# A change to a kernel

A Trainium2 kernel in raw Bass. Each change is traced through the code before it is run; then its result is given, and at the end why.

## The inputs

From the reference program:

~~~python
D_MODEL = 1024
BATCH = 1
SEQ = 1024
DEPTH = 1
CTX_LEN = 256
GRID_W = 64
N_MOD = 6
EPS = 1e-6
GLA_HEADS = 4
GLA_DK = 64
GLA_DV = 128
GLA_LR = 16
GLA_TAU = 16.0
GLA_CHUNK = 64
ML_HEADS = 4
ML_DH = 128
ML_CHUNK = 64
CONV_K = 3
N_GROUPS = 4
EXP_PER_GROUP = 8
N_EXPERTS = N_GROUPS * EXP_PER_GROUP
TOP_K = 2
D_EXPERT = 512
MOE_BLOCK = 128
GLA_QK_W = GLA_HEADS * GLA_DK
GLA_V_W = GLA_HEADS * GLA_DV
ML_W = ML_HEADS * ML_DH
MIX_W = GLA_V_W + ML_W
IN_SPLITS = (GLA_QK_W, GLA_QK_W, GLA_V_W, GLA_V_W, 2 * GLA_LR, 2 * ML_W, ML_W, ML_W, 2 * ML_HEADS, 2 * ML_HEADS)
IN_W = sum(IN_SPLITS)
MIX_WIDTH = 512
N_BRANCH = 4
MLA_HEADS = 8
QK_NOPE = 64
QK_ROPE = 32
V_HEAD = 64
Q_LORA = 384
KV_LORA = 256
ROPE_THETA = 10000.0
Q_BLOCK = 128
POOL_WINDOWS = (2, 4, 8, 16)
POOL_GROUP = MIX_WIDTH // 4
SSD_HEADS = 8
SSD_HEADDIM = 64
SSD_GROUPS = 2
SSD_STATE = 64
SSD_CHUNK = 128
CONV_WIDTH = 4
SSD_XBC = SSD_HEADS * SSD_HEADDIM + 2 * SSD_GROUPS * SSD_STATE
LRU_BLOCKS = 8
def setup_inputs(seed=0):
    out = dict(first_inputs(seed))
    for name, value in second_inputs(seed + 1).items():
        if name != "x":
            out[name + "_2"] = value
    return out
def setup_inputs(seed=0):
    import zlib
    import numpy as np
    out = dict(_drawn_inputs(seed))
    spreads = {}
    factors = {'ml_conv_b': 8.0,
     'ml_i_b': 8.0,
     'ml_norm_g': 3.014,
     'router_group_b': 3.49,
     'router_expert_b': 4.253,
     'q_norm_2': 8.0,
     'kv_norm_2': 8.0,
     'ssd_conv_b_2': 48.168,
     'ssd_d_2': 39.336,
     'lru_conv_b_2': 12.986,
     'lru_b_a_2': 200.0,
     'lru_b_i_2': 64.0,
     'g_ple_2': 200.0,
     'pool_scale_2': 5.961,
     'ssd_dt_bias_2': 64.0,
     'ssd_a_log_2': 8.0,
     'ssd_norm_2': 8.0,
     'lru_w_a_2': 2.925,
     'g_mlp_2': 3.628}
    for name, (base, spread) in spreads.items():
        noise = np.random.default_rng([zlib.crc32(name.encode()), seed]).standard_normal(out[name].shape)
        drawn = base * np.exp(spread * noise) if base else spread * noise
        out[name] = __import__('jax').numpy.asarray(drawn.astype(out[name].dtype))
    for name, factor in factors.items():
        out[name] = (out[name] * factor).astype(out[name].dtype)
    return out
~~~

## The kernel

This version passes the check below. Parts that the changes do not touch are left out, as marked.

~~~python
import math
from contextlib import ExitStack
import numpy as np
import concourse.bass as bass
from concourse import mybir
F32 = mybir.dt.float32
I32 = mybir.dt.int32
F32R = mybir.dt.float32r
U32 = mybir.dt.uint32
ALU = mybir.AluOpType
ACT = mybir.ActivationFunctionType
AX = mybir.AxisListType
P = 128
D = 1024
KD = D // P
SEQ, CTX = 1024, 256
# ... lines 17 to 27 left out
class Stage:
# ... lines 29 to 32 left out
    def __exit__(self, *a):
        if self.used and a[0] is None:
# ... lines 35 to 53 left out
def chunks_of(total, step=BANK):
    return [(a, min(step, total - a)) for a in range(0, total, step)]
# ... lines 56 to 101 left out
class Head:
    NT, SLABS, RING = 2 * KD, 4, 3
    PIECES = [(0, BANK), (BANK, BANK), (2 * BANK, CTX)]
    def __init__(self, nc, s, q, A, C, hh, hl, banks):
# ... lines 106 to 114 left out
        (self.c_in, self.silu, self.used, self.squared, self.gathered, self.summed, self.meant, self.rooted, self.inverted, self.scaled, self.own, self.made,
         self.high) = (s.sem("h_" + n) for n in (
             "c_in", "silu", "used", "squared", "gathered", "summed", "meant", "rooted", "inverted", "scaled", "own", "made", "high"))
        self.moved, self.turned = s.sem("h_moved"), s.sem("h_turned")
# ... lines 119 to 132 left out
    def scalar(self, act):
        S = self.nc.scalar
# ... lines 135 to 146 left out
        for n in range(self.SLABS):
            act.wait_ge(self.used, 2 * n + 2)
            S.activation(self.rows[:, n * BANK:(n + 1) * BANK], self.slab[n][0:2, :], ACT.Copy).then_inc(self.moved, 1)
        for i, (a, m) in enumerate(self.PIECES):
            for k in range(KD):
                n = i * KD + k
                act.wait_ge(self.made, n + 1)
                S.activation(self.h[0][:, k, a:a + m], self.y[n % 4][:, 0:m], ACT.Copy).then_inc(self.high, 1)
    def tensor(self, pe):
# ... lines 156 to 167 left out
        for n in range(self.NT):
            if n % 4 == 0:
                pe.wait_ge(self.moved, n // 4 + 1)
            mm = self.nc.tensor.transpose(self.pm[:, 2 * n:2 * n + 2], self.rows[:, n * P:(n + 1) * P], self.C["ident"][0:2, 0:2])
        mm.then_inc(self.turned, 1)
    def vector(self, dve):
# ... lines 174 to 203 left out
        for i, (a, m) in enumerate(self.PIECES):
            for k in range(KD):
# ... lines 206 to 212 left out
                V.tensor_scalar(y[:, BANK - m if i == 0 else 0:BANK if i == 0 else m], self.x[:, k, a:a + m], gain[:, 1, k:k + 1], shift[:, 0, k:k + 1], ALU.mult, ALU.add).then_inc(self.made, 1)
# ... lines 214 to 228 left out
class Inputs:
    def __init__(self, nc, s, A, R, hh, hl, banks):
# ... lines 231 to 236 left out
        self.filled, self.begun, self.taken, self.rounded, self.turned, self.placed = (
            s.sem("z_" + n) for n in ("filled", "begun", "taken", "rounded", "turned", "placed"))
        self.w_in, self.split, self.used, self.stored = s.sems("w_in", 2), s.sems("split", 2), s.sems("used", 2), s.sems("z_stored", 3)
        self.made = self.moved = 0
        self.first = len(self.pieces) - sum(map(sum, MEMORY_FILLS))
        self.bank = [i % 3 if i < self.first else i % 2 for i in range(len(self.pieces))]
# ... lines 243 to 269 left out
    def multiply(self, pe, count=1):
        for i in range(self.made, min(self.made + count, len(self.pieces))):
            n, a, m, last = self.pieces[i]
            j = n % 2
            pe.wait_ge(self.split[j], n // 2 + 1)
            earlier = [x for x in range(i) if self.bank[x] == self.bank[i]]
            if earlier:
                pe.wait_ge(self.taken, earlier[-1] + 1)
            if n == 0:
                self.head.ready(pe, i)
            out = self.banks[self.bank[i]][:, 0:m]
            for k in range(KD):
                part = slice(k * P, (k + 1) * P)
                mm = product3(self.nc, out, (self.high[j][:, part], self.low[j][:, part]), (self.h[0][:, k, a:a + m], self.h[1][:, k, a:a + m]), k == 0, k == KD - 1)
            mm.then_inc(self.used[j] if last else self.begun, 1)
            self.made += 1
    def rest(self, i):
        return self.A["ada_w"][Head.SLABS + i // 4][:, i % 4 * D:(i % 4 + 1) * D]
    def modulate(self, dve, count):
        for i in range(self.quarters, min(self.quarters + count, N_REST)):
# ... lines 290 to 301 left out
    def reduce(self, pe, out, count):
        for s in range(self.sums, min(self.sums + count, N_REST // 4)):
# ... lines 304 to 312 left out
    def arrived(self, eng, i):
# ... lines 314 to 316 left out
        else:
            eng.wait_ge(self.begun, sum(not p[3] for p in self.pieces[:i + 1]))
    def take(self, act, count, to=None):
        S = self.nc.scalar
        for i in range(self.moved, min(self.moved + count, len(self.pieces))):
            n, a, m, last = self.pieces[i]
            src = self.banks[self.bank[i]][:, 0:m]
            self.arrived(act, i)
            if i in self.slot:
                use = [x for x in self.slot if self.slot[x] == self.slot[i] and x < i]
                if use and max(use) in self.rows:
                    act.wait_ge(self.turned, self.rows.index(max(use)) + 1)
                if use and max(use) in self.out:
                    act.wait_ge(self.stored[self.slot[i]], 16 * sum(x in self.out for x in use))
                S.activation(self.ob[self.slot[i]][:, 0:m], src, ACT.Copy).then_inc(self.taken, 1)
            else:
                dst = to(n, a, m)
                for x, (d, lo, hi) in enumerate(dst):
                    ins = S.activation(d, src[:, lo:hi] if len(d.shape) == 2 else src[:, lo:hi].rearrange("p (r c) -> p r c", c=GRID_W), ACT.Copy)
                ins.then_inc(self.taken, 1)
            self.moved += 1
# ... lines 338 to 360 left out
class Embedding:
    UNITS = 2 * KD
    def __init__(self, nc, s, A, R, Z, hs, mem):
        self.nc, self.A, self.R, self.Z, self.mem, self.raw = nc, A, R, Z, mem, mem.emb_raw
        self.high, self.low = ([hs[:, x, k, 0:D] for k in range(4)] for x in range(2))
        self.arrived, self.rounded, self.split, self.made, self.taken = (s.sem("e_" + n) for n in ("arrived", "rounded", "split", "made", "taken"))
        self.stored = s.sems("e_stored", 3)
        self.multiplied = self.moved = 0
    def gpsimd(self, pool):
        A, g = self.A, self.nc.gpsimd
        parts = [A["pT"][:, 0, :], A["pT"][:, 1, :], *(A["w_ple"][4 * x:4 * x + 4, :, D:D + 2 * P].rearrange("n p c -> p n c") for x in range(2))]
        pool.wait_ge(self.mem.start, 2)
        for i, part in enumerate(parts):
# ... lines 374 to 376 left out
            pool.dma_start(raw if i < 2 else raw.rearrange("p (n c) -> p n c", n=4), part).then_inc(self.arrived, 16)
# ... lines 378 to 383 left out
    def multiply(self, pe, count):
        for m in range(self.multiplied, min(self.multiplied + count, self.UNITS)):
            n, c = divmod(m, 2)
            if m == 0:
                pe.wait_ge(self.split, 4)
                pe.wait_ge(self.Z.taken, len(self.Z.pieces))
            if m >= 2:
                pe.wait_ge(self.taken, m - 1)
            cut = slice(c * BANK, (c + 1) * BANK)
            for k in range(2):
                w = slice((n % 4 * 2 + k) * P, (n % 4 * 2 + k + 1) * P)
                x = 2 + n // 4
                mm = product3(self.nc, self.Z.banks[m % 2][:], (self.high[x][:, w], self.low[x][:, w]), (self.high[k][:, cut], self.low[k][:, cut]), k == 0, k == 1)
            mm.then_inc(self.made, 1)
            self.multiplied += 1
    def take(self, act, count):
        for m in range(self.moved, min(self.moved + count, self.UNITS)):
            n, c = divmod(m, 2)
            j = m % 3
            if m < 3:
                act.wait_ge(self.Z.stored[j], 16 * sum(self.Z.slot[i] == j for i in self.Z.out))
            else:
                act.wait_ge(self.stored[j], 16 * (m // 3))
            act.wait_ge(self.made, m + 1)
            self.nc.scalar.activation(self.Z.ob[j][:], self.Z.banks[m % 2][:], ACT.Copy).then_inc(self.taken, 1)
            act.wait_ge(self.taken, m + 1)
            act.dma_start(self.R["pw"][n][:, c * BANK:(c + 1) * BANK], self.Z.ob[j][:]).then_inc(self.stored[j], 16)
            self.moved += 1
# ... lines 412 to 464 left out
class Linear:
# ... lines 466 to 544 left out
        S, u = self.nc.scalar, self.u
# ... lines 546 to 550 left out
        S, g, u, f = self.nc.scalar, self.g, self.u, self.f
# ... lines 552 to 570 left out
    def step_tensor(self, pe, n, fills):
# ... lines 572 to 587 left out
        self.Z.multiply(pe, fills[0])
# ... lines 589 to 603 left out
        self.Z.multiply(pe, fills[1])
# ... lines 605 to 649 left out
class Memory:
    W = ML_D + 1
    def __init__(self, nc, s, q, A, R, Z, banks, C, earlier):
        self.nc, self.A, self.R, self.Z, self.C, self.earlier = nc, A, R, Z, C, earlier
# ... lines 654 to 658 left out
        with Stage(nc, q.name + "a") as t:
            self.ig, self.fg, self.t, self.unit = (t.sb(n, [64, TOT]) for n in ("ig", "fg", "t", "unit"))
# ... lines 661 to 683 left out
    def gates_vector(self, dve):
        V, st = self.nc.vector, Steps(dve, self.own)
        ig, fg, t, unit = self.ig, self.fg, self.t, self.unit
# ... lines 687 to 690 left out
        st.then(V.memset(unit[:], 1.0))
# ... lines 692 to 699 left out
        for d in range(2):
            for r, c, first in seg[d]:
                st.then(V.tensor_tensor_scan(out=t[r, c], data0=unit[r, c], data1=fg[r, c],
                                             initial=0.0 if first is None else t[r, 0:1], op0=ALU.mult, op1=ALU.add))
# ... lines 704 to 706 left out
        for d in range(2):
            for r, c, first in seg[d]:
                st.then(V.tensor_tensor_scan(out=fg[r, c], data0=ig[r, c], data1=ig[r, c],
                                             initial=0.0 if first is None else fg[r, 0:1], op0=ALU.max, op1=ALU.max))
# ... lines 711 to 718 left out
        S = self.nc.scalar
# ... lines 720 to 725 left out
        S = self.nc.scalar
# ... lines 727 to 743 left out
    def tensor(self, pe, fills):
# ... lines 745 to 750 left out
        for n in range(NCH):
# ... lines 752 to 766 left out
            Z.multiply(pe, fills[n][0])
            self.emb.multiply(pe, EMBED_FILLS[n][0])
# ... lines 769 to 773 left out
            Z.multiply(pe, fills[n][1])
            self.emb.multiply(pe, EMBED_FILLS[n][1])
# ... lines 776 to 789 left out
            Z.multiply(pe, fills[n][2])
            self.emb.multiply(pe, EMBED_FILLS[n][2])
    def scalar(self, act, fills):
        S, Z = self.nc.scalar, self.Z
        for n in range(NCH):
# ... lines 795 to 801 left out
            Z.take(act, fills[n][0] + fills[n][1])
            self.emb.take(act, EMBED_FILLS[n][0] + EMBED_FILLS[n][1])
            if i > 0:
                self.store(act, n - 1)
            Z.take(act, fills[n][2])
            self.emb.take(act, EMBED_FILLS[n][2])
# ... lines 808 to 816 left out
        both = lambda x: x[:, 0:2 * W].rearrange("p (d t) -> p d t", t=W)
# ... lines 818 to 886 left out
def first_scans(nc, A, R, mod, C):
    with Stage(nc, "zs") as s:
# ... lines 889 to 902 left out
        with nc.Block() as block:
# ... lines 904 to 940 left out
            def _(pe):
                head.tensor(pe)
                Z.multiply(pe, 4)
                for n in range(3):
                    lin.gates_tensor(pe, n)
                    Z.multiply(pe, 3)
                for x in range(12):
                    if x == 2:
                        lin.gates_tensor(pe, 3)
                    Z.multiply(pe, 1)
# ... lines 951 to 956 left out
                for x in range(12):
                    Z.multiply(pe, 1)
# ... lines 959 to 965 left out
                Z.multiply(pe, len(Z.pieces))
# ... lines 967 to 969 left out
            def _(act):
                head.scalar(act)
                Z.take(act, 4, lin.place)
                for n in range(2):
                    Z.take(act, 3, lin.place)
                    lin.gates_first(act, n)
                    lin.gates_second(act, n)
                Z.take(act, 3, lin.place)
                for x in range(12):
# ... lines 979 to 985 left out
                    Z.take(act, 1)
# ... lines 987 to 990 left out
                for n in range(NCH):
                    lin.kt_scalar(act, n)
                    Z.take(act, LINEAR_FILLS[n][0], lin.place)
# ... lines 994 to 996 left out
                    Z.take(act, LINEAR_FILLS[n][1], lin.place)
                lin.over(act)
                for x in range(12):
                    Z.take(act, 1)
# ... lines 1001 to 1007 left out
                Z.take(act, len(Z.pieces))
# ... lines 1009 to 1023 left out
class Bridge:
# ... lines 1025 to 1042 left out
        self.hot, self.both, self.cum = s.sb("hot", [P, NCX, 2, NE]), s.sb("both", [P, NCX, NE]), s.sb("cum", [P, NCX, NE])
# ... lines 1044 to 1179 left out
    def tensor(self, pe):
# ... lines 1181 to 1189 left out
        def unit(u):
            pe.wait_ge(self.split, u + 1)
            if u % KD == 0:
                pe.wait_ge(self.left, 4 * (u // KD) + 4)
            if u == 1:
                pe.wait_ge(self.bias_read, 1)
            if u >= self.NB:
                pe.wait_ge(self.x1_done, u - self.NB + 1)
            cut, j = self.half(u // KD), u % self.NW
            for k in range(KD):
                at = slice(k * P, (k + 1) * P)
                mm = product3(self.nc, self.banks[u % self.NB][:], (self.wh[j][:, at], self.wl[j][:, at]), (self.mixh[:, k, cut], self.mixl[:, k, cut]), k == 0, k == KD - 1)
            mm.then_inc(self.used, 1)
# ... lines 1203 to 1215 left out
        def total(c):
# ... lines 1217 to 1237 left out
        def count():
# ... lines 1239 to 1260 left out
        unit(0)
        for u in range(1, 8):
            if u <= 4:
                turn(u + 3)
            unit(u)
            logit(u - 1)
        unit(8)
        spread()
        logit(7)
        unit(9)
        total(0)
        logit(8)
        unit(10)
        logit(9)
        turn_logits(0)
        for u in range(11, 15):
            unit(u)
            logit(u - 1)
            rows(u - 11)
        unit(15)
        logit(14)
        logit(15)
        total(1)
# ... lines 1284 to 1288 left out
        count()
# ... lines 1290 to 1292 left out
        S = self.nc.scalar
# ... lines 1294 to 1662 left out
def experts(nc, A, R, C, B):
    U = 4 * D
    with Stage(nc, "ex") as s:
# ... lines 1666 to 1672 left out
        px, py, pg, pu, pt = s.ps("px", [P, 2 * BANK]), s.ps("py", [P, 2 * BANK]), s.ps("pg"), s.ps("pu"), s.ps("pt")
# ... lines 1674 to 1679 left out
        with nc.Block() as block:
            def count(eng):
                return eng.value_load(pairs[0:1, 0:1], min_val=NE // 2, max_val=NBLK // 2)
            @block.sync
            def _(sp):
                def unit(m, slot, e, part):
                    if not isinstance(m, int) or m >= 3:
                        sp.wait_ge(left, m * 2 - 4)
                    sp.dma_start(raw[slot][:], A["expert_w"][e * 3 + part]).then_inc(raw_in[slot], 16)
                first = sp.value_load(owner[0:1, 1:2], min_val=0, max_val=NE - 1)
                unit(2, 2, first, 0)
                unit(3, 0, 0, 2)
                n = count(sp)
                with sp.Fori(0, n) as i:
                    for j in range(2):
# ... lines 1695 to 1697 left out
                        unit(b * 3 + 4, 1, after, 1)
                        unit(b * 3 + 5, 2, later, 0)
                        unit(b * 3 + 6, 0, after, 2)
            @block.gpsimd
            def _(pool):
# ... lines 1703 to 1715 left out
                n = count(pool)
# ... lines 1717 to 1725 left out
            def _(pe):
# ... lines 1727 to 1731 left out
                def up(u, out, start, j, halves=(0, 1)):
                    for x_ in halves:
# ... lines 1734 to 1746 left out
                n = count(pe)
# ... lines 1748 to 1769 left out
            def _(act):
# ... lines 1771 to 1791 left out
                n = count(act)
# ... lines 1793 to 1818 left out
            def _(dve):
# ... lines 1820 to 1831 left out
                n = count(dve)
# ... lines 1833 to 1890 left out
class Join:
# ... lines 1892 to 2023 left out
        S = self.nc.scalar
# ... lines 2025 to 2052 left out
        weigh(7)
        for t in range(5, NCX):
            square(t)
        root(1)
        for k in range(KD):
            round_(1, k)
    def tensor(self, pe, unit):
        T, C = self.nc.tensor, self.C
        def turn(t):
            pe.wait_ge(self.mixed, t + 1)
            if t >= 2:
                pe.wait_ge(self.added, KD * (t - 1))
            for k in range(KD):
                mm = T.transpose(self.pt[t % 2][k // 4][:, k % 4 * P:(k % 4 + 1) * P], self.y[t % 2][:, k * P:(k + 1) * P], C["ident"][:])
            mm.then_inc(self.turned, 1)
        def sums(t):
            pe.wait_ge(self.squared, t + 1)
            if t == 4:
                pe.wait_ge(self.meant, 1)
            if t == 0:
                pe.wait_ge(self.own, 3)
            for k in range(KD):
                mm = T.matmul(self.ps[:, 2 * t:2 * t + 2], self.sq[t % 2][:, k * P:(k + 1) * P], self.w2[:, k, :], start=k == 0, stop=k == KD - 1)
            mm.then_inc(self.summed, 1)
        def spread(out, c, x):
            for t in range(4 * c, 4 * c + 4):
                T.matmul(out[:, t % 4 * P:(t % 4 + 1) * P], self.v2[:, t, x:x + 1].broadcast_to([P, P]), C["ident"][:], start=True, stop=True).then_inc(self.spread, 1)
        turn(0)
        turn(1)
        for t in range(2, 4):
            sums(t - 2)
            turn(t)
        sums(2)
        sums(3)
        turn(4)
        pe.wait_ge(self.inverted, 1)
        spread(self.pr[0], 0, 1)
        turn(5)
        unit(0)
        turn(6)
        turn(7)
        sums(4)
        sums(5)
        sums(6)
        sums(7)
# ... lines 2098 to 2106 stand in the diff
    def __init__(self, nc, s, A, R, h, banks):
        self.nc, self.R, self.h, self.total, self.banks = nc, R, h, 2 * N_UG, banks
# ... lines 2109 to 2115 stand in the diff
                sp.wait_ge(self.W.split[n % 2], n // 2)
            sp.dma_start(self.W.raw[n % 2][:], self.W.w[n]).then_inc(self.W.w_in[n % 2], 16)
    def fill(self, pool):
        self.nc.gpsimd.memset(self.W.one[:], 1.0).then_inc(self.W.filled, 1)
    def halve(self, pool, n):
        W, g, j = self.W, self.nc.gpsimd, n % 2
        pool.wait_ge(W.filled, 1)
        pool.wait_ge(W.w_in[j], 16 * (n // 2 + 1))
        if n >= 2:
            pool.wait_ge(W.used[j], n // 2)
        g.tensor_tensor(W.high[j][:], W.raw[j][:], W.one[:].broadcast_to([P, D]), ALU.mult).then_inc(W.rounded, 1)
# ... lines 2127 to 2139 stand in the diff
                if n == 0:
                    self.join.ready(pe, c, k)
                mm = product3(self.nc, self.banks[m % len(self.banks)][:], self.W.tile(n % 2, k), (self.h[0][:, k, cut], self.h[1][:, k, cut]),
                              k == 0, k == KD - 1)
                if k == KD - 1:
                    mm.then_inc(self.W.used[n % 2] if c else self.begun, 1)
    def multiply(self, pe, count=1):
        for m in range(self.made, min(self.made + count, self.total)):
# ... lines 2148 to 2153 stand in the diff
            if c:
                act.wait_ge(self.W.used[n % 2], n // 2 + 1)
            else:
                act.wait_ge(self.begun, n + 1)
                if n >= 2:
                    act.wait_ge(self.stored[n % 2], n // 2 * 16)
            self.nc.scalar.activation(self.ob[n % 2][:, c * BANK:(c + 1) * BANK], self.banks[m % len(self.banks)][:], ACT.Copy).then_inc(self.taken, 1)
            self.moved += 1
    def store(self, sp, n):
        sp.wait_ge(self.taken, 2 * n + 2)
        dst = self.R["u"][n] if n < N_U else self.R["gates"][n - N_U]
        sp.dma_start(dst, self.ob[n % 2][:]).then_inc(self.stored[n % 2], 16)
    def landed(self, eng, n):
        eng.wait_ge(self.stored[n % 2], (n // 2 + 1) * 16)
class Rope:
    def __init__(self, nc, s, A):
        self.nc, self.A = nc, A
        self.cos, self.sin, self.swap = s.sb("cos", [P, SEQ]), s.sb("sin", [P, SEQ]), s.sb("swap", [P, P])
        self.got, self.angled, self.own, self.done = s.sem("r_got"), s.sem("r_angled"), s.sem("r_own"), s.sem("r_done")
    def room(self, q):
        self.pos, self.inv = q.sb("pos", [P, SEQ], I32), q.sb("inv", [P, 1])
    def load(self, sp):
        sp.dma_start(self.pos[:], self.A["positions"].broadcast_to([P, SEQ])).then_inc(self.got, 16)
        sp.dma_start(self.inv[:], self.A["rope_inv"]).then_inc(self.got, 16)
        sp.dma_start(self.swap[:], self.A["swap"]).then_inc(self.got, 16)
    def vector(self, dve):
        V, st, cosf, sinf = self.nc.vector, Steps(dve, self.own), self.cos, self.sin
        dve.wait_ge(self.got, 48)
        st.then(V.tensor_copy(sinf[:], self.pos[:]))
        st.then(V.tensor_scalar(sinf[:], sinf[:], self.inv[:], None, ALU.mult))
        st.then(V.tensor_scalar(cosf[:], sinf[:], 1.0 / (2 * math.pi), None, ALU.mult))
        st.then(V.tensor_scalar(cosf[:], cosf[:], ROUND, None, ALU.add))
        st.then(V.tensor_scalar(cosf[:], cosf[:], ROUND, None, ALU.subtract))
        st.then(V.scalar_tensor_tensor(sinf[:], cosf[:], -TWO_PI_HI, sinf[:], ALU.mult, ALU.add))
        st.then(V.scalar_tensor_tensor(sinf[:], cosf[:], -TWO_PI_LO, sinf[:], ALU.mult, ALU.add))
        st.then(V.tensor_scalar(cosf[:], sinf[:], math.pi / 2, -2 * math.pi, ALU.is_gt, ALU.mult))
        st.then(V.scalar_tensor_tensor(cosf[:], sinf[:], math.pi / 2, cosf[:], ALU.add, ALU.add))
        st.then(V.tensor_scalar(cosf[:], cosf[:], 3.1415925, -3.1415925, ALU.min, ALU.max))
        V.tensor_scalar(sinf[:], sinf[:], 3.1415925, -3.1415925, ALU.min, ALU.max).then_inc(self.angled, 1)
    def scalar(self, act):
        act.wait_ge(self.angled, 1)
        self.nc.scalar.activation(self.cos[:], self.cos[:], ACT.Sin).then_inc(self.done, 1)
        self.nc.scalar.activation(self.sin[:], self.sin[:], ACT.Sin).then_inc(self.done, 1)
def conv_causal(V, st, out, x, w):
    st.then(V.tensor_scalar(out, x[:, 0:SEQ], w(0), None, ALU.mult))
# ... lines 2199 to 2201 left out
class Recurrence:
    FIRST, NEXT = 6, (4, 4, 4, 2)
    def __init__(self, nc, s, q, A, R, F, banks):
        self.nc, self.A, self.R, self.F, self.ps = nc, A, R, F, banks
# ... lines 2206 to 2261 left out
    def tensor(self, pe):
        self.F.multiply(pe, self.FIRST)
        for n in range(4):
# ... lines 2265 to 2270 left out
            self.F.multiply(pe, self.NEXT[n])
    def scalar(self, act, between):
        S, a, t, sp8 = self.nc.scalar, self.a, self.t, self.sp8
# ... lines 2274 to 2278 left out
        for n in range(4):
# ... lines 2280 to 2284 left out
            self.F.take(act, 1)
# ... lines 2286 to 2288 left out
            self.F.take(act, 1)
# ... lines 2290 to 2295 left out
            self.F.take(act, self.NEXT[n] - 2)
# ... lines 2297 to 2304 left out
class Pooling:
    def __init__(self, nc, s, q, A, R, F, banks, buf):
        self.nc, self.A, self.R, self.F, self.ps, self.buf = nc, A, R, F, banks, buf
# ... lines 2308 to 2310 left out
        self.got, self.u_in, self.pooled, self.summed, self.own, self.moved = (
            s.sem("p_" + n) for n in ("got", "u_in", "pooled", "summed", "own", "moved"))
# ... lines 2313 to 2338 left out
    def tensor(self, pe):
        self.F.multiply(pe, 4)
        for g in range(4):
            pe.wait_ge(self.pooled, g + 1)
            if g >= 2:
                pe.wait_ge(self.moved, 2 * (g - 1))
            for c in range(2):
                self.nc.tensor.matmul(self.ps[2 * (g % 2) + c][:], self.w[:, g, :], self.d[g % 2][:, c * BANK:(c + 1) * BANK], start=True, stop=True).then_inc(self.summed, 1)
            self.F.multiply(pe, 1)
    def scalar(self, act):
        self.F.take(act, 4)
        act.wait_ge(self.got, 48)
        for g in range(4):
            act.wait_ge(self.summed, 2 * g + 2)
            for c in range(2):
                self.nc.scalar.activation(self.d[g % 2][:, c * BANK:(c + 1) * BANK], self.ps[2 * (g % 2) + c][:], ACT.Copy, scale=self.sc[:, g:g + 1]).then_inc(self.moved, 1)
            self.F.take(act, 1)
            act.wait_ge(self.moved, 2 * g + 2)
# ... lines 2357 to 2360 left out
class StateSpace:
    def __init__(self, nc, s, q, A, R, F, banks, C, earlier):
        self.nc, self.A, self.R, self.F, self.ps, self.C, self.earlier = nc, A, R, F, banks, C, earlier
# ... lines 2364 to 2367 left out
        self.cw, self.cb, self.gn, self.ms = q.sb("cw", [P, 6, 4]), q.sb("cb", [P, 6]), q.sb("gn", [P, 4]), q.sb("ms", [P, NCK])
# ... lines 2369 to 2375 left out
        (self.got, self.x_in, self.dt_in, self.z_in, self.own, self.convd, self.silu, self.turned, self.moved, self.d_turned, self.ready, self.exped, self.summed,
         self.rowed, self.lready, self.lexped, self.masked, self.xb_done, self.y_done, self.z_silu, self.z_turned, self.gated, self.squared, self.rooted,
         self.scaled, self.o_turned, self.o_moved, self.stored, self.first, self.begun) = (s.sem("s_" + n) for n in (
             "got", "x_in", "dt_in", "z_in", "own", "convd", "silu", "turned", "moved", "d_turned", "ready", "exped", "summed", "rowed", "lready", "lexped",
             "masked", "xb_done", "y_done", "z_silu", "z_turned", "gated", "squared", "rooted", "scaled", "o_turned", "o_moved", "stored", "first", "begun"))
# ... lines 2381 to 2400 left out
    def vector(self, dve):
# ... lines 2402 to 2411 left out
        st.then(V.tensor_tensor(self.incl[:], C["earlier"][:], C["ident"][:], ALU.add))
# ... lines 2413 to 2432 left out
        dve.wait_ge(self.moved, NCK)
# ... lines 2434 to 2456 left out
        V.tensor_scalar(self.ms[:], self.ms[:], 1.0 / (SH * SHD), EPS, ALU.mult, ALU.add).then_inc(self.gated, 1)
        dve.wait_ge(self.rooted, 1)
        st.then(V.reciprocal(self.ms[:], self.ms[:]))
        for i in range(NCK):
            V.tensor_scalar(self.y[:, i], self.y[:, i], self.ms[:, i:i + 1], None, ALU.mult).then_inc(self.scaled, 1)
    def tensor(self, pe):
        mm_, ps, C = self.nc.tensor.matmul, self.ps, self.C
        turn = self.nc.tensor.transpose
        self.F.multiply(pe, 10)
# ... lines 2466 to 2472 left out
        self.F.multiply(pe, 2)
# ... lines 2474 to 2477 left out
        for i in range(NCK):
            if i >= 2:
                pe.wait_ge(self.moved, i - 1)
# ... lines 2481 to 2484 left out
            if i % 4 == 3:
                self.F.multiply(pe, 1)
# ... lines 2487 to 2493 left out
        pe.wait_ge(self.moved, NCK)
        rows(0)
        for i in range(NCK):
# ... lines 2497 to 2499 left out
            mm_(ps[3][:, 0:256], self.xo[r[0], 5, i * P:(i + 1) * P], self.S[r[0], 0:256], start=True, stop=True).then_inc(self.begun, 1)
            mm_(ps[4][:], self.bt[:, i], self.xb[:], start=True, stop=True).then_inc(self.summed, 1)
            pe.wait_ge(self.begun, i + 1)
            mm_(ps[3][:, 256:512], self.xo[r[1], 5, i * P:(i + 1) * P], self.S[r[1], 256:512], start=True, stop=True).then_inc(self.summed, 1)
            self.F.multiply(pe, 1)
# ... lines 2505 to 2511 left out
        self.F.multiply(pe, 1)
# ... lines 2513 to 2519 left out
        self.F.multiply(pe, 3)
        for i in range(NCK):
# ... lines 2522 to 2527 left out
            if i % 4 == 3:
                self.F.multiply(pe, 1)
    def scalar(self, act):
        S, ps = self.nc.scalar, self.ps
# ... lines 2532 to 2534 left out
        for n in range(6):
            self.F.take(act, 1 if n < 2 else 2)
# ... lines 2537 to 2543 left out
        self.F.take(act, 2)
        for i in range(NCK):
            act.wait_ge(self.turned, i + 1)
            S.activation(self.xt[:, i], ps[i % 2][:], ACT.Copy)
            S.activation(self.bt[:, i], ps[2 + i % 2][:, 0:P], ACT.Copy).then_inc(self.moved, 1)
            if i % 4 == 3:
                self.F.take(act, 1)
# ... lines 2551 to 2554 left out
        for i in range(NCK):
            act.wait_ge(self.lready, i + 1)
            S.activation(self.L[i % 2][:], self.L[i % 2][:], ACT.Exp).then_inc(self.lexped, 1)
            self.F.take(act, 1)
        act.wait_ge(self.z_in, 64)
        for n in range(4):
            S.activation(self.z[:, n, :], self.z[:, n, :], ACT.Silu).then_inc(self.z_silu, 1)
        self.F.take(act, 1)
        for i in range(NCK):
            act.wait_ge(self.gated, i + 1)
            S.activation(self.M[:].rearrange("p h t -> p (h t)")[:, i % 2 * BANK:(i % 2 + 1) * BANK], self.y[:, i], ACT.Square, accum_out=self.ms[:, i:i + 1]).then_inc(self.squared, 1)
            if i % 2:
                act.wait_ge(self.squared, i + 1)
        self.F.take(act, 3)
        act.wait_ge(self.gated, NCK + 1)
        S.activation(self.ms[:], self.ms[:], ACT.Sqrt).then_inc(self.rooted, 1)
        for i in range(NCK):
            act.wait_ge(self.o_turned, i + 1)
            for n in range(4):
                ins = S.activation(self.yT[:, n, i * P:(i + 1) * P], ps[2 + i % 2][:, n * P:(n + 1) * P], ACT.Copy, scale=self.gn[:, n:n + 1])
            ins.then_inc(self.o_moved, 1)
            if i % 4 == 3:
                self.F.take(act, 1)
        act.wait_ge(self.o_moved, NCK)
        act.dma_start(self.R["y"][8:12].rearrange("k p t -> p k t"), self.yT[:, 0:4, :]).then_inc(self.stored, 16)
    def over(self, eng):
        eng.wait_ge(self.stored, 16)
class Attention:
    QB = SEQ // P
    SCALE = (NOPE + ROPE) ** -0.5
    def __init__(self, nc, s, q, A, R, F, banks, C, rope, earlier):
        self.nc, self.A, self.R, self.F, self.ps, self.C, self.rope, self.earlier = nc, A, R, F, banks, C, rope, earlier
        self.q, self.k = [q.sb(f"q{j}", [P, SEQ]) for j in range(2)], [q.sb(f"k{j}", [P, SEQ]) for j in range(2)]
        self.v, self.cq, self.ckv, self.kr, self.t = (q.sb(n, [P, k, SEQ]) for n, k in (("v", 4), ("cq", 3), ("ckv", 2), ("kr", 1), ("t", 1)))
        self.v = self.v[:].rearrange("p k (c n) -> p (k c) n", c=2)
        self.kr, self.t = self.kr[:, 0], self.t[:, 0]
        self.wq, self.wk = [q.sb(f"wq{j}", [P, QL]) for j in range(2)], [q.sb(f"wk{j}", [P, KVL]) for j in range(2)]
        self.gq, self.gkv = q.sb("gq", [P, 3]), q.sb("gkv", [P, 2])
        self.pr, self.pT = [q.sb(f"pr{j}", [P, SEQ]) for j in range(2)], [q.sb(f"pT{j}", [P, SEQ]) for j in range(2)]
        self.o, self.yT = [q.sb(f"o{j}", [P, self.QB, P]) for j in range(2)], q.sb("yT", [P, SEQ])
        self.mx, self.sm = [q.sb(f"mx{j}", [P, 2]) for j in range(2)], [q.sb(f"sm{j}", [P, 2]) for j in range(2)]
        self.rs, self.sq, self.wv = self.pr, self.pT[0], self.pT[1][:].rearrange("p (n m) -> p n m", n=2)
        (self.got, self.w_in, self.squared, self.meaned, self.meant, self.rooted, self.normed, self.own, self.q_made, self.q_moved, self.swapped, self.turned_q,
         self.rotated, self.k_made, self.k_done, self.v_made, self.v_moved, self.scored, self.maxed, self.exped, self.turned, self.moved, self.summed,
         self.taken, self.o_turned, self.o_moved, self.stored) = (s.sem("a_" + n) for n in (
# ... lines 2600 to 2605 stand in the diff
        F.multiply(pe, 4)
        for c in range(2):
            for n in range(5):
                pe.wait_ge(self.squared, c * 5 + n + 1)
                mm_(ps[c if n < 3 else 2 + c][:], C["ones"][:], self.sq[:, (c * 5 + n) % 2 * BANK:((c * 5 + n) % 2 + 1) * BANK],
                    start=n in (0, 3), stop=n in (2, 4)).then_inc(self.meaned, 1)
        F.multiply(pe, 3)
        pe.wait_ge(self.normed, 5)
        pe.wait_ge(self.rope.done, 2)
        def query(h):
            pe.wait_ge(self.w_in, 32 * (h + 1))
            for c in range(2):
                for n in range(3):
                    mm = mm_(ps[c][:], self.wq[h % 2][:, n * P:(n + 1) * P], self.cq[:, n, c * BANK:(c + 1) * BANK], start=n == 0, stop=n == 2)
                mm.then_inc(self.q_made, 1)
        def swap(src):
            for c in range(2):
                mm = mm_(ps[2 + c][:], self.rope.swap[:], src[:, c * BANK:(c + 1) * BANK], start=True, stop=True)
            mm.then_inc(self.turned_q, 1)
        def key(h):
            for c in range(2):
                for n in range(2):
                    mm = mm_(ps[c][:], self.wk[h % 2][:, n * P:(n + 1) * P], self.ckv[:, n, c * BANK:(c + 1) * BANK], start=n == 0, stop=n == 1)
                mm.then_inc(self.k_made, 1)
        def score(n):
            h, b = divmod(n, self.QB)
            w = (b + 1) * P
            for x, (a, m) in enumerate(chunks_of(w)):
                mm = mm_(ps[x][:, 0:m], self.q[h % 2][:, b * P:(b + 1) * P], self.k[h % 2][:, a:a + m], start=True, stop=True)
            mm.then_inc(self.scored, 1)
        def pair(p):
            pe.wait_ge(self.taken, 16 * (p + 1))
            for b in range(self.QB):
                mm = turn(ps[2 + b // 4][:, b % 4 * P:(b % 4 + 1) * P], self.o[p % 2][:, b], C["ident"][:])
            mm.then_inc(self.o_turned, 1)
        def ready(h):
            pe.wait_ge(self.rotated, h + 2)
            pe.wait_ge(self.k_done, 2 * h + 2)
        swap(self.kr)
        for c in range(self.QB):
            if c >= 2:
                pe.wait_ge(self.v_moved, c - 1)
            for n in range(2):
                mm = mm_(ps[c % 2][:], self.ckv[:, n, c * P:(c + 1) * P], self.wv[:, n, :], start=n == 0, stop=n == 1)
            mm.then_inc(self.v_made, 1)
        pe.wait_ge(self.v_moved, self.QB)
        query(0)
        F.multiply(pe, 1)
        pe.wait_ge(self.q_moved, 2)
        pe.wait_ge(self.swapped, 1)
        swap(self.q[0])
        key(0)
        F.multiply(pe, 1)
        ready(0)
        score(0)
        for n in range(MH * self.QB):
            h, b = divmod(n, self.QB)
            last = b == self.QB - 1
            pe.wait_ge(self.exped, n + 1)
            pe.wait_ge(self.moved, self.T0[n])
            pe.wait_ge(self.o_moved, h // 2 * 2)
            if b == 0:
                pe.wait_ge(self.swapped, h + 2)
            for g in range(self.NT[b]):
                for x in range(4 * g, min(4 * g + 4, b + 1)):
                    mm = turn(ps[2 + g][:, (x - 4 * g) * P:(x - 4 * g + 1) * P], self.pr[n % 2][:, x * P:(x + 1) * P], C["ident"][:])
                mm.then_inc(self.turned, 1)
            if not last:
# ... lines 2674 to 2680 stand in the diff
                mm = mm_(ps[4][:, n % 2 * P:n % 2 * P + VH], self.pT[n % 2][:, x * P:(x + 1) * P], self.v[:, x, h * VH:(h + 1) * VH], start=x == 0, stop=x == b)
            mm.then_inc(self.summed, 1)
            if last:
                if h + 1 < MH:
                    pe.wait_ge(self.q_moved, 2 * h + 4)
                    swap(self.q[(h + 1) % 2])
                    key(h + 1)
                if h % 2:
# ... lines 2689 to 2698 stand in the diff
            e.over(act)
        for n in range(U_CQ, U_CQ + 5):
            F.landed(act, n)
        def weights(h):
            act.wait_ge(self.w_in, 32 * h)
            act.dma_start(self.wq[h % 2][:], self.A["w_uq"][h]).then_inc(self.w_in, 16)
            act.dma_start(self.wk[h % 2][:], self.A["w_uk"][h]).then_inc(self.w_in, 16)
        for dst, src in ((self.cq[:], self.R["u"][U_CQ:U_CQ + 3].rearrange("n p t -> p n t")), (self.ckv[:], self.R["u"][U_CKV:U_CKV + 2].rearrange("n p t -> p n t")),
                         (self.kr, self.R["u"][U_KR]), (self.gq[:], self.A["q_norm"]), (self.gkv[:], self.A["kv_norm"]), (self.wv, self.A["w_uv"])):
            act.dma_start(dst, src).then_inc(self.got, 16)
        weights(0)
        F.take(act, 4)
        act.wait_ge(self.got, 96)
        for c in range(2):
            for n in range(5):
                m = c * 5 + n
                src = self.cq[:, n] if n < 3 else self.ckv[:, n - 3]
                if m >= 2:
                    act.wait_ge(self.meaned, m - 1)
                S.activation(self.sq[:, m % 2 * BANK:(m % 2 + 1) * BANK], src[:, c * BANK:(c + 1) * BANK], ACT.Square).then_inc(self.squared, 1)
        for w in range(2):
            act.wait_ge(self.meant, 2 * w + 2)
            S.activation(self.rs[w][:], self.rs[w][:], ACT.Sqrt).then_inc(self.rooted, 1)
        F.take(act, 3)
        for c in range(self.QB):
            act.wait_ge(self.v_made, c + 1)
            S.activation(self.v[:, c, :], ps[c % 2][:], ACT.Copy).then_inc(self.v_moved, 1)
        def query(h):
            for c in range(2):
                act.wait_ge(self.q_made, 2 * h + c + 1)
                S.activation(self.q[h % 2][:, c * BANK:(c + 1) * BANK], ps[c][:], ACT.Copy).then_inc(self.q_moved, 1)
        def weigh(n):
            w = (n % self.QB + 1) * P
            act.wait_ge(self.maxed, n + 1)
            for x, (a, m) in enumerate(chunks_of(w)):
                ins = S.activation(self.pr[n % 2][:, a:a + m], ps[x][:, 0:m], ACT.Exp, bias=self.mx[n % 2][:, 1:2], scale=self.SCALE,
                                   accum_out=self.sm[n % 2][:, x:x + 1])
            ins.then_inc(self.exped, 1)
        def pair(p):
            act.wait_ge(self.o_turned, p + 1)
            if p:
                act.wait_ge(self.stored, 16 * p)
            for x in range(2):
                S.activation(self.yT[:, x * BANK:(x + 1) * BANK], ps[2 + x][:], ACT.Copy).then_inc(self.o_moved, 1)
            act.wait_ge(self.o_moved, 2 * p + 2)
            act.dma_start(self.R["y"][p], self.yT[:]).then_inc(self.stored, 16)
        query(0)
# ... lines 2746 to 2751 stand in the diff
            for g in range(self.NT[b]):
                m = min(4, b + 1 - 4 * g)
                act.wait_ge(self.turned, self.T0[n] + g + 1)
                S.activation(self.pT[n % 2][:, g * BANK:g * BANK + m * P], ps[2 + g][:, 0:m * P], ACT.Copy).then_inc(self.moved, 1)
            if not last:
# ... lines 2757 to 2767 stand in the diff
                        weights(h + 2)
    def vector(self, dve):
        V, ps, st = self.nc.vector, self.ps, Steps(dve, self.own)
        for w, width in enumerate((QL, KVL)):
            for c in range(2):
                dve.wait_ge(self.meaned, c * 5 + (3, 5)[w])
                V.tensor_scalar(self.rs[w][:, c * BANK:(c + 1) * BANK], ps[2 * w + c][:], 1.0 / width, EPS, ALU.mult, ALU.add).then_inc(self.meant, 1)
        for w, (src, kt, gain) in enumerate(((self.cq, 3, self.gq), (self.ckv, 2, self.gkv))):
            dve.wait_ge(self.rooted, w + 1)
            st.then(V.reciprocal(self.rs[w][:], self.rs[w][:]))
            for n in range(kt):
                V.scalar_tensor_tensor(src[:, n], src[:, n], gain[:, n:n + 1], self.rs[w][:], ALU.mult, ALU.mult).then_inc(self.normed, 1)
        def rotate(x, n):
            dve.wait_ge(self.turned_q, n + 1)
            dve.wait_ge(self.rotated, n)
            for c in range(2):
                ins = V.tensor_tensor(self.t[:, c * BANK:(c + 1) * BANK], ps[2 + c][:], self.rope.sin[:, c * BANK:(c + 1) * BANK], ALU.mult)
            ins.then_inc(self.swapped, 1)
            st.then(V.tensor_tensor(x, x, self.rope.cos[:], ALU.mult))
            dve.wait_ge(self.swapped, n + 1)
            V.tensor_tensor(x, x, self.t, ALU.add).then_inc(self.rotated, 1)
        def key(h):
            dve.wait_ge(self.rotated, 1)
            for c in range(2):
                dve.wait_ge(self.k_made, 2 * h + c + 1)
                V.tensor_tensor(self.k[h % 2][:, c * BANK:(c + 1) * BANK], ps[c][:], self.kr[:, c * BANK:(c + 1) * BANK], ALU.add).then_inc(self.k_done, 1)
        def greatest(n):
            b = n % self.QB
            w = (b + 1) * P
            mx, S = self.mx[n % 2], ps[b // 4]
            dve.wait_ge(self.scored, n + 1)
            at = w - P - b // 4 * BANK
            st.then(V.tensor_tensor(S[:, at:at + P], S[:, at:at + P], self.C["cutq"][:], ALU.add))
            if b < 4:
                st.then(V.reduce_max(mx[:, 0:1], S[:, 0:w], AX.X))
            else:
                V.reduce_max(mx[:, 0:1], ps[0][:], AX.X)
                st.then(V.reduce_max(mx[:, 1:2], S[:, 0:w - BANK], AX.X))
                st.then(V.tensor_tensor(mx[:, 0:1], mx[:, 0:1], mx[:, 1:2], ALU.max))
            V.tensor_scalar(mx[:, 1:2], mx[:, 0:1], -self.SCALE, None, ALU.mult).then_inc(self.maxed, 1)
        rotate(self.kr, 0)
        rotate(self.q[0][:], 1)
        key(0)
        greatest(0)
        for n in range(MH * self.QB):
            h, b = divmod(n, self.QB)
            last = b == self.QB - 1
# ... lines 2815 to 2832 left out
def mixers(nc, A, R, C, h, gains):
    with Stage(nc, "m") as s:
        banks = [s.ps(f"b{j}") for j in range(8)]
        F, rope = Projection(nc, s, A, R, h, banks[5:8]), Rope(nc, s, A)
# ... lines 2837 to 2847 left out
        with nc.Block() as block:
# ... lines 2849 to 2879 left out
            def _(pe):
                join.tensor(pe, lambda *ms: F.unit(pe, *ms))
# ... lines 2882 to 2885 left out
                F.multiply(pe, N_UG * 2)
            @block.scalar
            def _(act):
                join.scalar(act)
                F.take(act, lru.FIRST)
# ... lines 2891 to 2894 left out
                F.take(act, N_UG * 2)
# ... lines 2896 to 2904 left out
def merge(nc, A, R, high, rest):
    with Stage(nc, "me") as s:
# ... lines 2907 to 2915 left out
        total = 4 * KD
        with nc.Block() as block:
# ... lines 2918 to 2920 left out
            def _(sp):
                sp.dma_start(yr[:], y_of(BRANCHES[0])).then_inc(y_in, 16)
                for n in range(total):
# ... lines 2924 to 2931 left out
                    if n % KD == 2 and n + KD < total:
# ... lines 2933 to 2938 left out
            def _(pe):
                for n in range(total):
# ... lines 2941 to 2955 left out
            def _(act):
# ... lines 2957 to 2961 left out
                for n in range(total):
                    act.wait_ge(g_in[n % 4], 16 * (n // 4 + 1))
                    nc.scalar.activation(g[n % 4][:], g[n % 4][:], ACT.Sigmoid).then_inc(gated, 1)
                    if n % KD == 5 and n + KD < total:
                        halve(n // KD + 1)
                    if n >= total - KD + 1:
                        k = n - (total - KD) - 1
                        act.wait_ge(added, total - 2 * KD + k + 1)
                        nc.scalar.activation(high[:, k], acc[:, k], ACT.Copy).then_inc(rounded, 1)
                act.wait_ge(added, total - KD)
                nc.scalar.activation(high[:, KD - 1], acc[:, KD - 1], ACT.Copy).then_inc(rounded, 1)
            @block.vector
            def _(dve):
# ... lines 2975 to 2983 left out
                for n in range(total):
# ... lines 2985 to 3014 left out
class Tail:
# ... lines 3016 to 3040 left out
    def order(self):
        units = [(self.WO, c, 0, n) for c in range(2) for n in range(KD)]
        parts = [(c, q) for c in range(2) for q in range(4)]
        for x, (c, q) in enumerate(parts):
            units += [(self.UP, c, q, n) for n in range(1 if x else 0, KD)]
            units.append((self.UP, *parts[x + 1], 0) if x + 1 < len(parts) else (self.GATE, 0, 0, 0))
# ... lines 3047 to 3137 left out
        S = self.nc.scalar
# ... lines 3139 to 3398 left out
~~~

## The check

Each version is built for the chip and then run in the instruction-level simulator with its race detector on. The run must end, and the outputs must be finite and agree with the reference within bounds. A version can fail by a data race, a semaphore race, a deadlock, NaN or inf, wrong values, a read of memory that it has not written, or a refusal by the build. The simulator fills memory that was never written with NaN and refuses most reads of bytes that still belong to an earlier tile.

## Change 1, to the kernel above

~~~diff
--- before.py
+++ after.py
@@ -2098,9 +2098,9 @@
         pe.wait_ge(self.inverted, 2)
         spread(self.pr[1], 1, 1)
         pe.wait_ge(self.added, KD * NCX)
-        unit(1, 2)
         for c in range(2):
             spread(self.pf[c], c, 0)
+        unit(1, 2)
     def ready(self, pe, c, k):
         pe.wait_ge(self.low_odd if k % 2 else self.low_even, 4 * c + k // 2 + 1)
 class Projection:
@@ -2109,7 +2109,7 @@
         self.W = Weights(nc, s, A["w_ug"], D, N_UG)
         self.ob = [s.sb(f"ob{j}", [P, SEQ]) for j in range(2)]
         self.begun, self.taken, self.stored = s.sem("begun"), s.sem("u_taken"), s.sems("u_stored", 2)
-        self.made = self.moved = 0
+        self.made = self.moved = self.parts = 0
     def load(self, sp, n):
         if n < N_UG:
             if n >= 2:
@@ -2127,13 +2127,13 @@
         pool.wait_ge(W.rounded, n + 1)
         g.tensor_tensor(W.low[j][:], W.raw[j][:], W.high[j][:].bitcast(F32), ALU.subtract).then_inc(W.split[j], 1)
     AHEAD = 3
-    def unit(self, pe, *ms):
-        for m in ms:
+    def unit(self, pe, *ms, part=None):
+        for m in ms if part != 1 else ():
             if m % 2 == 0:
                 pe.wait_ge(self.W.split[m // 2 % 2], m // 4 + 1)
             if m >= len(self.banks):
                 pe.wait_ge(self.taken, m - len(self.banks) + 1)
-        for k in range(KD):
+        for k in range(KD) if part is None else range(part * KD // 2, (part + 1) * KD // 2):
             for m in ms:
                 n, c = divmod(m, 2)
                 cut = slice(c * BANK, (c + 1) * BANK)
@@ -2148,6 +2148,10 @@
             if m >= self.AHEAD:
                 self.unit(pe, m)
             self.made += 1
+    def halves(self, pe, count):
+        for x in range(self.parts, min(self.parts + count, 2 * (self.total - self.made))):
+            self.unit(pe, self.made + x // 2, part=x % 2)
+            self.parts += 1
     def take(self, act, count=1):
         for m in range(self.moved, min(self.moved + count, self.total)):
             n, c = divmod(m, 2)
@@ -2600,6 +2604,7 @@
              "got", "w_in", "squared", "meaned", "meant", "rooted", "normed", "own", "q_made", "q_moved", "swapped", "turned_q", "rotated", "k_made", "k_done",
              "v_made", "v_moved", "scored", "maxed", "exped", "turned", "moved", "summed", "taken", "o_turned", "o_moved", "stored"))
         self.NT = [-(-(b + 1) // 4) for b in range(self.QB)]
+        self.fills = [2 - b % 2 for b in range(self.QB)]
         self.T0 = [sum(self.NT[x % self.QB] for x in range(n)) for n in range(MH * self.QB + 1)]
     def tensor(self, pe):
         mm_, ps, C, turn, F = self.nc.tensor.matmul, self.ps, self.C, self.nc.tensor.transpose, self.F
@@ -2674,7 +2679,7 @@
                 score(n + 1)
             elif h + 1 < MH:
                 query(h + 1)
-            F.multiply(pe, 1)
+            F.halves(pe, self.fills[b])
             pe.wait_ge(self.moved, self.T0[n + 1])
             pe.wait_ge(self.taken, n)
             for x in range(b + 1):
@@ -2689,10 +2694,11 @@
                     if h + 1 < MH:
                         pe.wait_ge(self.swapped, h + 3)
                     pair(h // 2)
-                F.multiply(pe, 1)
+                F.halves(pe, 2)
                 if h + 1 < MH:
                     ready(h + 1)
                     score(n + 1)
+        F.made += F.parts // 2
     def scalar(self, act):
         S, ps, F = self.nc.scalar, self.ps, self.F
         for e in self.earlier:
@@ -2746,6 +2752,11 @@
         F.take(act, 2)
         weigh(0)
         weights(1)
+        begun, made = 0, F.moved
+        def take(parts):
+            nonlocal begun
+            begun += parts
+            F.take(act, made + begun // 2 - F.moved)
         for n in range(MH * self.QB):
             h, b = divmod(n, self.QB)
             last = b == self.QB - 1
@@ -2757,11 +2768,11 @@
                 weigh(n + 1)
             elif h + 1 < MH:
                 query(h + 1)
-            F.take(act, 1)
+            take(self.fills[b])
             if last:
                 if h % 2:
                     pair(h // 2)
-                F.take(act, 1)
+                take(2)
                 if h + 1 < MH:
                     weigh(n + 1)
                     if h + 2 < MH:
~~~

### Trace

1. The diff in order.
 - Join `tensor`: the two `spread(self.pf[c], c, 0)` calls move ahead of `unit(1, 2)`.
 - `Projection.__init__`: adds the Python counter `parts = 0`.
 - `unit`: gains `part`, which limits the waits and the k range.
 - New `halves`: issues half units into the F banks `banks[5:8]`.
 - Attention: adds `fills`. On PE, two `F.multiply(pe, 1)` become `F.halves`, and `F.made` is corrected at the end. On ACT, `F.take` becomes a local `take` that counts halves.

2. Join: which banks does `pf` touch? In the old order `unit(1, 2)` wrote F banks 1 and 2 (b6, b7), and the `pf` spreads followed with no printed wait for those results to be taken. The assignment of `pf` is left out. In both orders the spread stands after `pe.wait_ge(self.added, KD * NCX)`, which is 64. `turn(t)` waits on `added >= 8*(t-1)` before it reuses a `pt` pair, so 64 means that every transpose result has been consumed. `ps` feeds the values behind `inverted`, and `inverted >= 2` is waited on earlier. A `pf` lying on `pt` or `ps` therefore has its old readers finished.

3. Join: is `v2[:, t, 0]` written by then? Column 1 for both halves is guarded by `inverted` 1 and 2. The writer of column 0 is in lines left out. Both columns come from the same `ps` pairs (`self.ps[:, 2 * t:2 * t + 2]`), whose sums precede `inverted >= 2`. The old order also had the `ready` waits of `unit(1, 2)` in between, so this remains a small doubt that the printed lines do not settle.

4. Join: does moving `unit(1, 2)` later block anything? The spreads have no waits of their own, and `self.spread` counts 4, 8, 12, 16 in the same sequence. Consumers of spread can only be released sooner. `unit(1, 2)` starts later, so whatever shared b6 or b7 has more time. No cycle appears.

5. `unit` with parts. `for m in ms if part != 1 else ()` iterates over the conditional expression, so part 0 waits and part 1 does not. With KD = 8, part 0 runs k = 0..3 and part 1 runs k = 4..7. The start flag `k == 0` occurs in part 0 only. The stop flag and `then_inc` at `k == KD - 1` occur in part 1 only. Each unit therefore increments `begun` or `used` once, as before. Calls with `part=None` keep their old body, the join lambda `F.unit(pe, *ms)` included.

6. Is an accumulation group damaged while it stands open between halves? Between the halves PE writes `ps[0]` to `ps[4]` (score, query, turns, sums). F uses `banks[5:8]`, bank `m % 3`. The Trainium skill's PSUM page says a `first_mm` clears the written bits of its own bank only, so starts in other banks leave the open sum alone. The next F operation is always part 1 of the same unit, because x increases by one. Nothing else starts in that bank.

7. `halves` indexing. `made` is constant through the attention loop, since both replaced calls were its only `multiply` calls there. The fills are 2,1,2,1,2,1,2,1 plus 2 at `last`. The running parts in head 0 are 2, 3, 5, 6, 8, 9, 11, 12, 14. The units touched from base M are M both parts; M+1 part 0; M+1 part 1 and M+2 both parts; M+3 part 0; and so on. Head 0 ends on 14, which is 7 whole units. Eight heads give 112 parts, or 56 units. The cap `2 * (total - made)` is even, so no half is left open, and `F.made += F.parts // 2` is exact.

8. Does ACT agree? Before the loop PE issues 4, 3, 1, 1 = 9 units and ACT takes 4, 3, 2 = 9. `made = F.moved` is then the same M, given equal counts in the earlier mixers. ACT's `begun // 2` gives 1, 1, 2, 3, 4, 4, 5, 6, 7, which is exactly the number of completed units at the matching PE points. ACT never waits on a unit whose second half stands later in PE's order. With the cap reached, `F.take` is bounded by `total`.

9. Could PE and ACT block each other? Part 0 of unit m waits for `taken >= m - 2`, so unit m-3 must be taken. At step n, with 5 parts, PE starts M+2 and needs M-1, which ACT took before the loop. With 14 parts PE starts M+6 and needs M+3, which the fourth step (6 parts, 3 units: M..M+2) plus the fifth step (8 parts) covers at b = 4. ACT's take at each step follows `weigh(n + 1)` or `query(h + 1)`, whose PE producers stand before `halves`. ACT's copies into `pT`, awaited by PE after `halves`, stand before ACT's take. No circle forms.

10. Is a bank overwritten or read during a write? Unit m shares a bank with m-3, and the wait in part 0 covers both parts. ACT reads unit m only after `begun` or `used`, both attached to the last matmul. Semaphores attached to that matmul signal completion, and the Trainium skill's TensorE page says matmuls complete in program order, so part 0 has landed too.

11. Weights. `halve` waits for `used[j] >= n // 2`, which rises only at the last matmul of the c = 1 unit. The high/low slot cannot be replaced between halves. `split` is waited on in part 0 of the even unit, before the odd unit in PE order.

12. Fewer units are asked for during attention: 7 per head instead of 9. Does something need the ones no longer asked for? `F.multiply(pe, N_UG * 2)` and `F.take(act, N_UG * 2)` in `mixers` would issue any remainder, using the corrected `made` and `moved`. Attention's `landed` waits stand before the loop. `StateSpace` has an `over` method while none is printed for Attention, which fits Attention being the last mixer; its place in the order is left out. On that reading, no mixer starves.

13. Operands, dtypes and shapes are unchanged, and there is no new memory. Sum order within each unit is k = 0..7 as before, so values hold.

14. Weighing. The half units close by counts, banks and semaphores. The riskiest new access is the earlier `pf` spread, which reads `v2` column 0 and writes `pf`. It stands behind `pe.wait_ge(self.inverted, 2)` and `pe.wait_ge(self.added, KD * NCX)`, with the writer unseen. The forecast is a pass, with a small remainder for a race at that spread.

Verdict before the run: it passes the check (chance of passing: 87 in 100).

### Result

The version passed the check. It also gave the right result on a Trainium2 chip.

## Why change 1 passed

A near version failed with a data race:

~~~text
PsumBankConflict: PSUM bank conflict (core 0): PE WRITE(m_b7) and the earlier Activation READ(m_b7) both use PSUM bank 7, partitions 0-31, and nothing orders them: the earlier instruction is Activation instruction #1424 and engine PE is only synchronized with Activation instructions through #1423.
Prior Instruction I-16517 : ACT Activation wait:S[m_used1]>=30 out=[dt.float32@m_ob1_set+512:[[1024, 128], [1, 512]]] in=[dt.float32@m_b7_set:[[512, 128], [1, 512]], 0, 1, 0] func=ActivationFunctionType.Copy  update:S[m_u_taken]++1
[cut]
~~~

From that version to this one:

~~~diff
--- before.py
+++ after.py
@@ -2699,4 +2699,5 @@
                     ready(h + 1)
                     score(n + 1)
+        F.made += F.parts // 2
     def scalar(self, act):
         S, ps, F = self.nc.scalar, self.ps, self.F
~~~

The easiest thing to break was the hand-over of the unit count. `halves` advances only `self.parts`, while `made` stays at its value from before the loop. The later `F.multiply(pe, N_UG * 2)` starts from `made`, and `F.made += F.parts // 2` brings it up to the units already issued.

The near version lacks only that line. Its tail therefore issues old units again, and their guard `pe.wait_ge(self.taken, m - len(self.banks) + 1)` is already met by an old count.

The message shows ACT reading `m_b7` after `m_used1>=30` into `m_ob1` at column 512. By `n // 2 + 1` that is n = 59, c = 1, so m = 119, and 119 % 3 = 2 is bank 7. The printed calls sum to 20 + 8 + 28 + 9 = 65 units before the loop. The first repeated unit is then likely m = 65, also bank 7 (65 % 3 = 2). It waits only for `taken >= 63`, while unit 119's copy needs 120. The message does not name the PE unit.

In the passing version, an uncapped run leaves `made` at 65 + 56 = 121, or the cap leaves it at `total`. No issued unit is repeated. The message states the missing order. The PSUM page forbids a TensorE write and a ScalarE read on one bank and quadrant at once.

The trace in hindsight. The forecast was right. Steps 7 and 12 decided it: the first holds `F.made += F.parts // 2` exact, the second ties the tail call to it. Step 7 is false in "M+1 part 1 and M+2 both parts": the third step adds two parts, indices 3 and 4, which are M+1 part 1 and M+2 part 0; M+2 part 1 comes with the sixth part. Its 112 parts hold only if `total` is at least 121, and N_UG is left out; the cap handles the other case. Steps 2 and 3 rested on the unprinted bank of `pf` and writer of `v2` column 0, step 12 on the unprinted order of the mixers. The pass settles those doubts for the checker. Step 14 named the spread as riskiest, while the near run broke at the count.

To carry over. When a loop issues work under a second counter, check that the first counter is advanced before any later call resumes from it; a stale index makes a monotonic semaphore wait pass at once and leaves the PSUM bank unguarded.
